# A change to a kernel

A Trainium2 kernel in Tile. Each change is traced through the code before it is run; then its result is given, and at the end why.

## The inputs

From the reference program:

~~~python
D_MODEL = 2048
BATCH = 1
SEQ = 256
DEPTH = 2
N_EVEN = (DEPTH + 1) // 2
N_ODD = DEPTH // 2
N_MEM = 256
ROPE_THETA = 500000.0
ROT_FRAC = 4
EPS = 1e-6
Q_BLOCK = 128
MLA_HEADS = 8
MLA_Q_RANK = 512
MLA_KV_RANK = 256
MLA_NOPE = 128
MLA_ROPE = 64
MLA_V = 128
MOBA_HEADS = 8
MOBA_DH = 128
MOBA_BLOCK = 256
MOBA_TOPK = 3
MOBA_QCHUNK = 32
SWA_HEADS = 16
SWA_KV_HEADS = 2
SWA_DH = 64
SWA_WINDOW = 128
DIL_HEADS = 6
DIL_DH = 128
DIL_PATTERNS = ((128, 1), (512, 4), (2048, 16))
MEM_HEADS = 4
MEM_DH = 128
MEMQ_W = MEM_HEADS * MEM_DH
EVEN_VW = MLA_HEADS * MLA_V + MOBA_HEADS * MOBA_DH + MEMQ_W
EVEN_SPLITS = (MLA_Q_RANK, MLA_KV_RANK, MLA_ROPE, 3 * MOBA_HEADS * MOBA_DH, MEMQ_W, EVEN_VW)
EVEN_IN = sum(EVEN_SPLITS)
ODD_VW = SWA_HEADS * SWA_DH + DIL_HEADS * DIL_DH + MEMQ_W
ODD_SPLITS = ((SWA_HEADS + 2 * SWA_KV_HEADS) * SWA_DH, 3 * DIL_HEADS * DIL_DH, MEMQ_W, ODD_VW)
ODD_IN = sum(ODD_SPLITS)
GRID_W = 64
CTX_LEN = 256
N_MIXERS = 2
N_LRU = (DEPTH + 1) // 2
def setup_inputs(seed=0):
    out = dict(first_inputs(seed))
    for name, value in second_inputs(seed + 1).items():
        if name != "x":
            out[name + "_2"] = value
    return out
def setup_inputs(seed=0):
    import zlib
    import numpy as np
    out = dict(_drawn_inputs(seed))
    spreads = {}
    factors = {'ev_norm_g': 8.0,
     'ev_q_norm_g': 8.0,
     'ev_kv_norm_g': 8.0,
     'ev_mem_norm_g': 8.0,
     'od_norm_g': 8.0,
     'od_sinks': 33.362,
     'od_mem_norm_g': 8.0,
     'final_norm_g': 2.807,
     'lru_conv_b_2': 3.117,
     'lru_gate_b_2': 25.695,
     'att_q_norm_2': 8.0,
     'att_k_norm_2': 8.0,
     'att_lambda_2': 6.981,
     'att_subln_2': 4.822}
    for name, (base, spread) in spreads.items():
        noise = np.random.default_rng([zlib.crc32(name.encode()), seed]).standard_normal(out[name].shape)
        drawn = base * np.exp(spread * noise) if base else spread * noise
        out[name] = __import__('jax').numpy.asarray(drawn.astype(out[name].dtype))
    for name, factor in factors.items():
        out[name] = (out[name] * factor).astype(out[name].dtype)
    return out
~~~

## The kernel

This version passes the check below. Parts that the changes do not touch are left out, as marked.

~~~python
import math
import numpy as np
import concourse.bass as bass
import concourse.tile as tile
from concourse import mybir
F32 = mybir.dt.float32
F32R = mybir.dt.float32r
BF16 = mybir.dt.bfloat16
I32 = mybir.dt.int32
AF = mybir.ActivationFunctionType
ALU = mybir.AluOpType
AX = mybir.AxisListType
P = 128
T = 256
D = 2048
KT = 16
EPS = 1e-6
RAW, MRAW, LATER, AHEAD, AHEAD2 = 4, 2, 0, 1000, 1000
FILL = [2, 2, 2, 1, 2, 2, 2, 1, 1, 2, 3]
HB = 8
SWAP16 = [(i + 16) % 32 for i in range(32)]
SWAP8 = [i + 8 if i < 8 else i - 8 if i < 16 else i for i in range(32)]
# ... lines 23 to 29 stand in the diff
for _name, _w in _VEC:
    _VOFF[_name] = (_n, _n + _w)
    _n += _w
NVEC = _n
class Stream:
# ... lines 35 to 38 left out
    def block(self, i):
        c, j = divmod(i, self.per)
        if c != self.cur:
            self.h, self.l = self.k.load_split(self.ap[c], self.pool)
            self.cur = c
        s = slice(j * self.width, (j + 1) * self.width)
        return self.h[:, s], self.l[:, s]
class Kern:
# ... lines 47 to 49 left out
    def load_split(self, src, pool=None):
        nc = self.nc
        n = src.shape[1]
        raw = self.wp.tile([P, n], F32, tag="raw", bufs=RAW, name="raw")
        nc.sync.dma_start(raw, src)
        if pool is None:
            h = self.wp.tile([P, n], F32R, tag="wh", bufs=3, name="wh")
            l = self.wp.tile([P, n], F32R, tag="wl", bufs=3, name="wl")
        else:
            h, l = (pool.tile([P, n], F32R, tag=t, bufs=1, name=t) for t in ("gh", "gl"))
        with self.tc.high_priority(offset=AHEAD):
            nc.scalar.activation(h, raw, AF.Copy)
            nc.vector.tensor_sub(l, raw, h.bitcast(F32))
        return h, l
    def ps(self, tag, shape=(P, 512)):
        bufs = {"A": 4, "S": 2, "B": 2}[tag]
        return self.pp.tile(list(shape), F32, tag=tag, bufs=bufs, name="ps" + tag)
    def vec(self, name, i=None, n=1):
        o, e = _VOFF[name]
        return self.vecs[:, o:e] if i is None else self.vecs[:, o + i:o + i + n]
# ... lines 70 to 73 left out
    def big(self, shape, name):
        return self.yp.tile(list(shape), F32, tag="y", bufs=16, name=name)
# ... lines 76 to 80 left out
    def proj(self, st, u, acts, n=T):
        p = self.ps("A")
        kt = len(acts)
        for k in range(kt):
            wh, wl = st.block(u * kt + k)
            xh, xl = acts[k]
            self.mm3(p[:, 0:n], wh, wl, xh, xl, k == 0, k == kt - 1)
        return p
    def proj_tok(self, st, g, acts, width, ready=None):
        ps = [self.ps("A"), self.ps("A")]
        kt = len(acts) or KT
        for k in range(kt):
            if ready is not None:
                ready(k)
            wh, wl = st.block(g * kt + k)
            xh, xl = acts[k]
            for t in range(2):
                s = slice(t * P, (t + 1) * P)
                self.mm3(ps[t][:, 0:width], xh[:, s], xl[:, s], wh, wl, k == 0, k == kt - 1)
        return ps
    def scaled_split(self, x2, gcols):
# ... lines 102 to 104 left out
        for i in range(2):
            nc.scalar.activation(h[:, i], x2[:, i], AF.Copy, scale=gcols[i])
            nc.vector.scalar_tensor_tensor(l[:, i], x2[:, i], gcols[i], hf[:, i], ALU.mult, ALU.subtract)
        return [(h[:, i], l[:, i]) for i in range(2)]
    def plain_split(self, y2):
        nc = self.nc
        h, l = self.act_pair()
        nc.scalar.activation(h, y2, AF.Copy)
        nc.vector.tensor_sub(l, y2, h.bitcast(F32))
        return [(h[:, i], l[:, i]) for i in range(2)]
    def sq_acc(self, acc, x, first, scale=1.0):
# ... lines 116 to 119 left out
            s = self.gp.tile([P, T], F32, tag="sq", bufs=2, name="sq")
            nc.scalar.activation(s, x, AF.Square, scale=scale)
            nc.vector.tensor_add(acc, acc, s)
    def sq_last(self, x, scale=1.0):
        s = self.gp.tile([P, T], F32, tag="sq", bufs=2, name="sq")
        self.nc.scalar.activation(s, x, AF.Square, scale=scale)
# ... lines 126 to 128 left out
    def rsqrt(self, y, v, w):
        nc = self.nc
        with self.tc.high_priority(offset=AHEAD2):
            nc.vector.tensor_scalar(y.bitcast(I32), v.bitcast(I32), 1, 0x7FFFFFFF, ALU.logical_shift_right, ALU.bitwise_xor)
            nc.vector.tensor_scalar_mul(y, y, 2.0 ** -65 / 1.4735)
            for _ in range(3):
                nc.vector.tensor_mul(w, y, y)
                nc.vector.scalar_tensor_tensor(w, w, -0.5, v, ALU.mult, ALU.mult)
                nc.vector.scalar_tensor_tensor(y, w, 1.5, y, ALU.add, ALU.mult)
    def col_sums(self, out, accs):
        for t in range(2):
            for i, acc in enumerate(accs):
                self.nc.tensor.matmul(out[:, t:t + 1], acc[:, t * P:(t + 1) * P], self.ones[:, 0:1],
                                      start=i == 0, stop=i == len(accs) - 1)
    def spread(self, out, col):
        self.nc.tensor.transpose(out, col.broadcast_to([P, P]), self.ident)
    def small(self):
        return self.gp.tile([P, 3, 12], F32, tag="small", bufs=4, name="small")
    def rstd(self, accs, n, pool, tag, bufs):
        nc = self.nc
        p = self.ps("S")
        self.col_sums(p, accs)
        r = pool.tile([P, T + 2], F32, tag=tag, bufs=bufs, name="rstd")
        sm = self.small()
# ... lines 153 to 159 left out
    def rope(self, out, p, c, s, rows, mask, tmp):
        nc = self.nc
        nc.vector.tensor_mul(out, p, c)
        nc.vector.stream_shuffle(tmp[0:rows], p[0:rows], mask)
        nc.vector.tensor_mul(tmp[0:rows], tmp[0:rows], s[0:rows])
        nc.vector.tensor_add(out[0:rows], out[0:rows], tmp[0:rows])
# ... lines 166 to 176 left out
    def mod_steps(self):
        nc = self.nc
        for i in range(2):
            for lo, hi in ((0, 16), (16, 24)):
                rs = 1 if i and lo else 2
                for q in range(4):
                    cb = self.gp.tile([P, 2, 512], F32, tag="cb", bufs=1, name="cb")
                    nc.sync.dma_start(cb, self.crow[q].unsqueeze(0).broadcast_to([P, 2, 512]))
                    for pair in range(lo, hi):
                        raw = self.wp.tile([P, 2, 512], F32, tag="mraw", bufs=MRAW, name="mraw")
                        nc.sync.dma_start(raw, self.a["mod_w"][i, q, pair])
                        with self.tc.high_priority(offset=-LATER):
                            for o in range(2):
                                for r in range(rs):
                                    junk = self.gp.tile([P, 512], BF16, tag="junk", bufs=1, name="junk")
                                    nc.vector.scalar_tensor_tensor(
                                        junk, raw[:, o], 1.0, cb[:, r], ALU.mult, ALU.mult,
                                        accum_out=self.part[:, 2 * pair + o, r, q:q + 1])
# ... lines 195 to 200 left out
    def fill(self, n):
        self.due += n
        while self.done + 1 <= self.due + 1e-6:
            self.done += 1
            next(self.filler, None)
    def fill_to(self, n):
        self.due = max(self.due, n)
        self.fill(0)
    def softmax_cols(self, S, P_, cuts, scale, tp, sink=None, mult=None):
        nc = self.nc
        st = tp.tile([P, 8], F32, tag="st", bufs=4, name="st")
# ... lines 212 to 215 left out
        for t, (c0, c1) in enumerate(cuts):
            nc.scalar.activation(P_[:, c0:c1], S[:, c0:c1], AF.Exp, bias=nb[:, t:t + 1], scale=scale,
                                 accum_out=None if mult is not None else l[:, t:t + 1])
# ... lines 219 to 233 left out
        for qt, (c0, c1) in enumerate(self.CAUSAL):
# ... lines 235 to 237 left out
    def pt_causal(self, P_, tp):
# ... lines 239 to 242 left out
        pt = tp.tile([P, 512], F32, tag="pt", bufs=2, name="pt")
# ... lines 244 to 255 left out
        nc.scalar.activation(th, g, AF.Tanh, scale=0.5)
# ... lines 257 to 259 left out
        self.ys = [self.big([P, 2, T], f"y{j}") for j in range(n)]
    def y_put(self, u, o, sg):
        self.nc.vector.scalar_tensor_tensor(self.ys[u // 2][:, u % 2], o, 0.5, sg, ALU.mult, ALU.mult)
    def mem_kv(self, name, stk, stv, tp, rb):
        nc = self.nc
        acc = self.new_acc()
        acts = []
        def ready(k):
# ... lines 268 to 270 left out
                raw = self.wp.tile([P, HB * 128], F32, tag="raw", bufs=RAW, name="raw")
# ... lines 272 to 280 left out
        ps = self.proj_tok(stv, 0, acts, 512, ready)
# ... lines 282 to 288 left out
    def mem_head(self, h, q, km, vm, tp):
        nc = self.nc
        S = self.ps("S")
        for t in range(2):
            nc.tensor.matmul(S[:, t * T:(t + 1) * T], q[:, t * P:(t + 1) * P], km[h // 2][:, h % 2], start=True, stop=True)
        P_ = tp.tile([P, 512], F32, tag="P", bufs=2, name="Pm")
        self.softmax_cols(S, P_, ((0, T), (T, 2 * T)), 128 ** -0.5, tp)
        t_ = self.ps("B")
        for kt in range(2):
# ... lines 298 to 300 left out
        pt = tp.tile([P, 512], F32, tag="pt", bufs=2, name="ptm")
        nc.scalar.activation(pt, t_, AF.Copy)
        o = self.ps("B")
        for kt in range(2):
# ... lines 305 to 308 left out
        acts = []
# ... lines 310 to 319 left out
    def layer0(self):
        nc, tc = self.nc, self.tc
        S = lambda n, w=128: Stream(self, self.a[n], w)
        with tc.tile_pool(name="t0", bufs=2) as tp:
# ... lines 324 to 331 left out
            tabs = tp.tile([P, 4, T], F32, tag="tabs", bufs=1, name="tabs")
# ... lines 333 to 343 left out
            st = S("ev_a")
# ... lines 345 to 361 left out
            kpe, kp, tmp = (tp.tile([P, T], F32, tag=t, bufs=b, name=t) for t, b in (("kpe", 1), ("tmp", 2), ("tmp", 2)))
# ... lines 363 to 366 left out
            stv = S("ev_vb", 512)
# ... lines 368 to 392 left out
            for h in range(8):
                qk = []
                for i in range(2):
# ... lines 396 to 398 left out
                    tmp = tp.tile([P, T], F32, tag="tmp", bufs=2, name="tmp")
                    self.rope(t, p[:, 0:T], tabs[:, 0], tabs[:, 1], 32, SWAP16, tmp)
                    qk.append(t)
                Sp = self.ps("S")
                self.scores_causal(Sp, [qk], mask)
                P_ = tp.tile([P, 512], F32, tag="P", bufs=2, name="P")
                self.softmax_cols(Sp, P_, self.CAUSAL, 128 ** -0.5, tp)
                pt = self.pt_causal(P_, tp)
# ... lines 407 to 412 left out
            stk, stv, stq = S("ev_uk"), S("ev_uv", 512), S("ev_uq")
# ... lines 414 to 418 left out
            for h in range(8):
                if h % 2 == 0:
                    qr = tp.tile([P, T], F32, tag="qr", bufs=2, name="qr")
                    p = self.proj(stq, h // 2 * 3, aq)
                    tmp = tp.tile([P, T], F32, tag="tmp", bufs=2, name="tmp")
# ... lines 424 to 430 left out
                Sp = self.ps("S")
                s = slice(64 * (h % 2), 64 * (h % 2) + 64)
                self.scores_causal(Sp, [(qn, kn), (qr[s], kpe[s])], mask)
                P_ = tp.tile([P, 512], F32, tag="P", bufs=2, name="P")
                self.softmax_cols(Sp, P_, self.CAUSAL, 192 ** -0.5, tp)
                pt = self.pt_causal(P_, tp)
# ... lines 437 to 447 left out
    def layer1(self, acts, acc):
        nc, tc = self.nc, self.tc
        S = lambda n, w=128: Stream(self, self.a[n], w)
        with tc.tile_pool(name="t1", bufs=2) as tp:
# ... lines 452 to 455 left out
            mult = tp.tile([P, 384], F32, tag="mult", bufs=1, name="mult")
# ... lines 457 to 459 left out
            tabs = rt
            for i in range(4):
                nc.vector.tensor_mul(tabs[:, i], rt[:, i], R)
            st = S("od_a")
# ... lines 464 to 467 left out
            tmp = tp.tile([P, T], F32, tag="tmp", bufs=2, name="tmp")
# ... lines 469 to 479 left out
                raw = self.wp.tile([P, HB * 128], F32, tag="raw", bufs=RAW, name="raw")
# ... lines 481 to 503 left out
            for pr in range(8):
# ... lines 505 to 507 left out
                tmp = tp.tile([P, T], F32, tag="tmp", bufs=2, name="tmp")
                self.rope(q, p[:, 0:T], tabs[:, 2], tabs[:, 3], P, SWAP8, tmp)
                pts = []
                for i in range(2):
                    s = slice(64 * i, 64 * i + 64)
                    Sp = self.ps("S")
                    self.scores_causal(Sp, [(q[s], kc[s])], masks[:, 0])
                    P_ = tp.tile([P, 512], F32, tag="P", bufs=2, name="P")
# ... lines 516 to 524 left out
            for h in range(6):
                qk = []
                for i in range(2):
# ... lines 528 to 530 left out
                    tmp = tp.tile([P, T], F32, tag="tmp", bufs=2, name="tmp")
                    self.rope(t, p[:, 0:T], tabs[:, 0], tabs[:, 1], 32, SWAP16, tmp)
                    qk.append(t)
                Sp = self.ps("S")
                self.scores_causal(Sp, [qk], masks[:, 1])
                P_ = tp.tile([P, 512], F32, tag="P", bufs=2, name="P")
                self.softmax_cols(Sp, P_, self.CAUSAL, 128 ** -0.5, tp, mult=mult)
                pt = self.pt_causal(P_, tp)
# ... lines 539 to 574 left out
    def lru(self, yacts):
        nc, tc = self.nc, self.tc
        S = lambda n, w=128: Stream(self, self.a[n], w)
        acts2 = [self.act_pair() for _ in range(KT)]
        with tc.tile_pool(name="t2", bufs=2) as tp:
# ... lines 580 to 593 left out
            p = self.ps("S")
            self.col_sums(p[:, 0:2], [accx, last[0]])
            self.col_sums(p[:, 2:4], [accg, last[1]])
            sm = self.small()
# ... lines 598 to 602 left out
            p = self.ps("S")
            for i in range(4):
                self.spread(p[:, i * P:(i + 1) * P], y[:, i:i + 1])
            r0, r = self.new_acc(), tp.tile([P, T], F32, tag="T", bufs=7, name="r")
# ... lines 607 to 614 left out
            flat = lambda h: h.rearrange("p a t -> p (a t)")
# ... lines 616 to 618 left out
            nc.vector.tensor_scalar_mul(gb, self.vec("gate_b"), 0.5)
            st, sg_ = S("lru_a"), Stream(self, self.a["lru_g"], 128, tp)
            cw = self.vec("conv_w")
            hs = {}
            first = [self.ps("A"), self.ps("A")]
            blocks = [st.block(i) for i in range(2 * KT)]
            for half in range(2):
                for i in range(2):
                    for k in range(KT):
                        h, l = acts2[k]
                        wh, wl = blocks[i * KT + k]
# ... lines 630 to 632 left out
            def chan(j):
# ... lines 634 to 654 left out
                for d in range(2):
                    ts = []
                    for g in range(2):
                        pg = self.ps("SB"[d])
                        wh, wl = sg_.block(4 * j + 2 * d + g)
                        self.mm3(pg, wh, wl, xh, xl, True, True)
                        t_ = tp.tile([P, 512], F32, tag="T", bufs=7, name="T")
# ... lines 662 to 665 left out
                    m = tp.tile([P, 512], F32, tag="T", bufs=7, name="m")
                    e = tp.tile([P, 512], F32, tag="T", bufs=7, name="e")
                    c4, c8 = (cf[:, z, d * KT + j:d * KT + j + 1] for z in range(2))
                    nc.scalar.activation(m, tr, AF.Tanh, scale=c4, bias=c4)
                    nc.scalar.activation(e, tr, AF.Exp, scale=c4, bias=c4)
                    nc.scalar.activation(tr, tr, AF.Exp, scale=c8, bias=c8)
                    nc.vector.scalar_tensor_tensor(tr, tr, 1.0, m, ALU.add, ALU.mult)
                    nc.scalar.activation(tr, tr, AF.Sqrt, scale=-0.25)
                    nc.vector.scalar_tensor_tensor(ti, ti, 1.0, xc, ALU.add, ALU.mult)
                    nc.vector.tensor_mul(ti, ti, tr)
                    if d == 0:
                        nc.vector.tensor_tensor_scan(h, e, ti, 0.0, ALU.mult, ALU.add)
                    else:
                        for a in range(2):
                            rv = lambda z: z[:, a * T:(a + 1) * T][:, ::-1]
                            nc.vector.tensor_tensor_scan(rv(m), rv(e), rv(ti), 0.0 if a == 0 else m[:, 0:1],
                                                         ALU.mult, ALU.add)
                        nc.vector.tensor_add(h, h, m)
            def gate(j):
                nonlocal u
                p = self.proj(st, u, acts, 512)
                u += 1
                th = tp.tile([P, 512], F32, tag="T", bufs=7, name="th")
                nc.scalar.activation(th, p, AF.Tanh, scale=0.5)
                nc.vector.scalar_tensor_tensor(th, th, 1.0, p, ALU.add, ALU.mult)
                nc.vector.scalar_tensor_tensor(hs[j], hs[j], 0.5, th, ALU.mult, ALU.mult)
            for kind, j in LRU_ORDER:
                chan(j) if kind == "u" else gate(j)
                if kind == "g":
                    nc.vector.scalar_tensor_tensor(xk(j), xk(j), gf[:, j:j + 1], r0, ALU.mult, ALU.mult)
                self.fill(FILL[8])
            yacts = []
            for j in range(KT):
                h, l = (flat(z) for z in self.act_pair())
                nc.scalar.activation(h, hs[j], AF.Copy)
                nc.vector.tensor_sub(l, hs[j], h.bitcast(F32))
                yacts.append((h, l))
        return yacts
    def lru_coef(self, tp):
        nc = self.nc
        lam = self.vec("lam")
        cf = self.cp.tile([P, 2, 32], F32, name="cf")
        w = tp.tile([P, 4, 32], F32, tag="T", bufs=7, name="cfw")
        a, s, s2, r = (w[:, i] for i in range(4))
        nc.scalar.activation(a, lam, AF.Abs)
        nc.scalar.activation(a, a, AF.Exp, scale=-1.0)
# ... lines 712 to 720 left out
        nc.vector.tensor_scalar(a, lam, -1.0, 0.0, ALU.mult, ALU.max)
        nc.vector.scalar_tensor_tensor(r, r, 2.0, a, ALU.mult, ALU.add)
# ... lines 723 to 725 left out
    def diff(self, cx, accx, accc):
        nc, tc = self.nc, self.tc
        S = lambda n, w=128: Stream(self, self.a[n], w)
        lam_init = 0.8 - 0.6 * math.exp(-0.3)
        acts2 = [self.act_pair() for _ in range(KT)]
        with tc.tile_pool(name="t3", bufs=2) as tp:
            g2 = self.vec("n2_g", 16, 16)
            p = self.ps("S")
            self.col_sums(p[:, 0:2], accx)
            self.col_sums(p[:, 2:4], accc)
            sm = self.small()
            v, w, y = (sm[:, i, 0:4] for i in range(3))
            nc.vector.tensor_scalar(v, p[:, 0:4], 1.0 / D, EPS, ALU.mult, ALU.add)
            self.rsqrt(y, v, w)
            p = self.ps("S")
            for i in range(4):
                self.spread(p[:, i * P:(i + 1) * P], y[:, i:i + 1])
            r = tp.tile([P, 2 * T], F32, tag="R", bufs=1, name="r")
            nc.scalar.activation(r, p, AF.Copy)
            self.fill_to(161)
            Al, Bl = self.mod_cols(1, 0, g2)
            Ac, Bc = self.mod_cols(1, 1, g2)
            for k in range(KT):
                self.mod_prep(acts2, 0, [k], lambda k: self.xs[k // 2][:, k % 2], r[:, 0:T], Al, Bl, tp, "e", 4)
                self.mod_prep(acts2, 1, [k], lambda k: cx[k // 2][:, k % 2], r[:, T:2 * T], Ac, Bc, tp, "e", 4)
            res = self.dp.tile([P, 8, 2 * T], F32, name="res")
            for j in range(8):
                nc.sync.dma_start(res[:, j], flat_(self.xs[j]))
# ... lines 754 to 763 stand in the diff
            nl = self.cp.tile([P, 4], F32, name="nl")
            nc.vector.tensor_mul(w[:, 0], lv[:, 0:64], lv[:, 64:128])
            nc.vector.tensor_mul(w[:, 1], lv[:, 128:192], lv[:, 192:256])
            nc.vector.tensor_reduce(nl[:, 0:2], w, AX.X, ALU.add)
            nc.scalar.activation(nl[:, 0:2], nl[:, 0:2], AF.Exp)
            nc.vector.tensor_sub(nl[:, 2:3], nl[:, 1:2], nl[:, 0:1])
            nc.vector.tensor_scalar_add(nl[:, 2:3], nl[:, 2:3], -lam_init)
# ... lines 771 to 839 stand in the diff
                    Sc = [self.ps("S"), self.ps("S")]
                    for c in range(2):
# ... lines 842 to 854 stand in the diff
                    nc.vector.tensor_mul(sm[:, 5:6], sm[:, 5:6], neglam)
                    nc.vector.tensor_scalar_mul(es[1], es[1], sm[:, 5:6])
                    nc.vector.scalar_tensor_tensor(es[0], es[0], sm[:, 4:5], es[1], ALU.mult, ALU.add)
                    t_ = self.ps("B")
                    for kt in range(4):
                        s = slice(kt * P, (kt + 1) * P)
                        nc.tensor.transpose(t_[:, s], es[0][:, s], self.ident)
# ... lines 862 to 882 stand in the diff
                u += 1
                th = tp.tile([P, T], F32, tag="th", bufs=1, name="th")
# ... lines 885 to 902 stand in the diff
            for j in range(8):
                self.xs[j] = self.xp.tile([P, 2, T], F32, tag="x", bufs=8, name="x")
                nc.sync.dma_start(flat_(self.xs[j]), res[:, j])
        return yacts
    def main(self):
        nc, tc = self.nc, self.tc
        S = lambda n, w=128: Stream(self, self.a[n], w)
        cp = self.cp
        self.ident = cp.tile([P, P], F32, name="ident")
        self.identb = cp.tile([P, P], BF16, name="identb")
        self.halves = cp.tile([P, P], F32, name="halves")
# ... lines 914 to 921 left out
        acc, acts = self.new_acc(), []
        def each0(u, x):
            self.sq_acc(acc, x, u == 0)
            if u % 2:
                acts.extend(self.scaled_split(self.xs[u // 2], [self.vec("od_g", u - 1), self.vec("od_g", u)]))
# ... lines 927 to 931 left out
        self.fill_to(97)
        cx = self.load_ctx()
        accx, accc = self.new_acc(), self.new_acc()
        st = S("lru_wo")
        for u in range(KT):
            p = self.proj(st, u, yacts, 512)
            x, c = self.xs[u // 2][:, u % 2], cx[u // 2][:, u % 2]
            nc.vector.scalar_tensor_tensor(x, p[:, T:512], self.mod_gate(0, 0, u), x, ALU.mult, ALU.add)
            nc.vector.scalar_tensor_tensor(c, p[:, 0:T], self.mod_gate(0, 1, u), c, ALU.mult, ALU.add)
            if u < KT - 1:
                self.sq_acc(accx, x, u == 0)
                self.sq_acc(accc, c, u == 0)
                self.fill(FILL[9])
            else:
                accx, accc = [accx, self.sq_last(x)], [accc, self.sq_last(c)]
# ... lines 947 to 953 stand in the diff
            x = self.xs[u // 2][:, u % 2]
            nc.vector.scalar_tensor_tensor(x, p[:, 0:T], self.mod_gate(1, 0, u), x, ALU.mult, ALU.add)
            nc.sync.dma_start(self.out[u], x)
    def dump_x(self):
        for u in range(KT):
# ... lines 959 to 966 stand in the diff
        LRU_ORDER.append(("u", _j + 2))
    LRU_ORDER.append(("g", _j))
def body(tc, a, out, dump=None):
    k = Kern(tc, a, out)
    k.dump = dump
    with tc.tile_pool(name="cp", bufs=1) as cp, \
            tc.tile_pool(name="wp", bufs=4) as wp, \
            tc.tile_pool(name="ap", bufs=16) as ap, \
            tc.tile_pool(name="yp", bufs=16) as yp, \
            tc.tile_pool(name="xp", bufs=8) as xp, \
            tc.tile_pool(name="gp", bufs=2) as gp, \
            tc.tile_pool(name="dp", bufs=1, space=bass.MemoryType.DRAM) as dp, \
            tc.tile_pool(name="pp", bufs=2, space=bass.MemoryType.PSUM) as pp:
        k.cp, k.wp, k.ap_, k.yp, k.xp, k.gp, k.dp, k.pp = cp, wp, ap, yp, xp, gp, dp, pp
        k.main()
def _units(w, cols=None):
    if cols is not None:
        w = w[:, cols]
    k, n = w.shape
    b = w.reshape(k // P, P, n // P, P).transpose(2, 0, 1, 3).reshape(-1, HB, P, P)
    return np.ascontiguousarray(b.transpose(0, 2, 1, 3)).reshape(-1, P, HB * P)
def _wide(w, width):
    k, n = w.shape
    per = HB * P // width
    b = w.reshape(k // P, P, n // width, width).transpose(2, 0, 1, 3).reshape(-1, per, P, width)
    return np.ascontiguousarray(b.transpose(0, 2, 1, 3)).reshape(-1, P, per * width)
def _feat(x):
    t, f = x.shape
    return np.ascontiguousarray(x.T.reshape(f // P, P, t).transpose(1, 0, 2)).reshape(P, -1)
def _cols(v):
    v = np.asarray(v)
    return v.reshape(-1, v.shape[-1] // P, P).transpose(2, 0, 1).reshape(P, -1)
def _rng(*spans):
    return np.concatenate([np.arange(a, b) for a, b in spans])
def _rope_tables():
    f32 = np.float32
    t = np.arange(T, dtype=f32)
    def ang(rot):
        inv = f32(1.0) / (f32(500000.0) ** (np.arange(0, rot, 2, dtype=f32) / f32(rot)))
        return (t[None, :] * inv.astype(f32)[:, None]).astype(f32)
    def fill(rows):
        c, s = np.ones((P, T), f32), np.zeros((P, T), f32)
        for p, (a, sign) in rows.items():
            c[p], s[p] = np.cos(a), sign * np.sin(a)
        return c, s
    a = ang(32)
    r128 = fill({**{i: (a[i], -1) for i in range(16)}, **{16 + i: (a[i], 1) for i in range(16)}})
    a = ang(64)
    rows = {}
    for h in range(2):
        for i in range(32):
            rows[64 * h + 32 * (i // 16) + i % 16] = (a[i], -1)
            rows[64 * h + 32 * (i // 16) + 16 + i % 16] = (a[i], 1)
    rmla = fill(rows)
    a = ang(16)
    rows = {}
    for h in range(2):
        for i in range(8):
            rows[64 * h + i] = (a[i], -1)
            rows[64 * h + 8 + i] = (a[i], 1)
# ... lines 1027 to 1042 stand in the diff
    d = q - k
    def lay(m):
        return np.concatenate([m[0:P, 0:P], m[P:T, 0:T]], 1)
    n = ((d >= 0) & (d <= 128)).astype(np.float32) + ((d >= 0) & (d % 4 == 0)) + ((d >= 0) & (d % 16 == 0))
    neg = lambda ok: np.where(lay(ok), 0.0, -1e30).astype(ml_dtypes.bfloat16)
    causal, swa, dil = neg(d >= 0), neg((d >= 0) & (d < 128)), neg(n > 0)
    return causal, np.ascontiguousarray(np.stack([swa, dil], 1)), lay(n).astype(np.float32)
def _layout(x):
    import ml_dtypes
    a = {}
    g = lambda n: np.asarray(x[n])
    a["x"], a["mem"], a["ctx"] = _feat(g("x")[0]), _feat(g("mem")[0]), _feat(g("ctx_2")[0])
    a["ident"] = np.eye(P, dtype=np.float32)
    a["identb"] = np.eye(P).astype(ml_dtypes.bfloat16)
# ... lines 1057 to 1064 stand in the diff
        "ev_mem_g": _cols(g("ev_mem_norm_g")), "ev_g": _cols(g("ev_norm_g")), "q_g": _cols(g("ev_q_norm_g")),
        "kv_g": _cols(g("ev_kv_norm_g")), "od_mem_g": _cols(g("od_mem_norm_g")), "od_g": _cols(g("od_norm_g")),
        "fin_g": _cols(g("final_norm_g")[None]), "n2_g": _cols(g("norm_g_2")),
# ... lines 1068 to 1076 stand in the diff
    pe = _rng((0, 16), (32, 48), (16, 32), (48, 64))
    cols = [_rng((0, 768)), 768 + pe, 768 + pe]
    gates = [4416 + 2048 + P * h for h in range(4)] + [4416 + 1024 + P * h for h in range(8)] + \
        [4416 + P * h for h in range(8)]
    units = []
    pend = None
    for i in range(20):
        if i < 4:
            units.append(3904 + P * i)
        elif i < 12:
            units += [832 + P * (i - 4), 832 + 1024 + P * (i - 4)]
        if pend is not None:
            units.append(gates[pend])
        pend = i
    units.append(gates[pend])
    cols += [np.arange(c, c + P) for c in units]
    a["ev_a"] = _units(w, np.concatenate(cols))
    a["ev_vb"] = _wide(w[:, 832 + 2048:832 + 3072], 512)
    wu = g("ev_w_uq")[0]
    cols = []
    for pr in range(4):
        h0, h1 = 192 * 2 * pr, 192 * (2 * pr + 1)
        cols += [h0 + 128 + pe, h1 + 128 + pe, np.arange(h0, h0 + P), np.arange(h1, h1 + P)]
    a["ev_uq"] = _units(wu, np.concatenate(cols))
    wk = g("ev_w_ukv")[0]
    a["ev_uk"] = _units(wk, _rng(*[(256 * h, 256 * h + P) for h in range(8)]))
    a["ev_uv"] = _wide(wk[:, _rng(*[(256 * h + P, 256 * h + 256) for h in range(8)])], 512)
    for n in ("ev", "od"):
        wm = g(n + "_w_mem_kv")[0]
        a[n + "_mem_k"], a[n + "_mem_v"] = _units(wm[:, 0:512]), _wide(wm[:, 512:1024], 512)
    a["ev_wo"] = _units(g("ev_w_out")[0][np.concatenate([np.arange(c - 4416, c - 4416 + P) for c in gates])])
    w = g("od_w_in")[0]
    pair = lambda p, o: _rng((o + 64 * p, o + 64 * p + 64), (o + 64 * (p + 8), o + 64 * (p + 8) + 64))
    span = lambda a, b: [np.arange(c, c + P) for c in range(a, b, P)]
    gates = span(4096 + 1792, 6400) + [pair(p, 4096) for p in range(8)] + span(4096 + 1024, 4096 + 1792)
    cols = [np.arange(1024, 1152)]
    pend = None
    for i in range(18):
        if i < 4:
            c = 3584 + P * i
            cols.append(np.arange(c, c + P))
        elif i < 12:
            cols.append(pair(i - 4, 0))
        else:
            c = 1280 + P * (i - 12)
            cols += [np.arange(c, c + P), np.arange(c + 768, c + 768 + P)]
        if pend is not None:
            cols.append(gates[pend])
        pend = i
    cols.append(gates[pend])
    a["od_a"] = _units(w, np.concatenate(cols))
    wv = w[:, _rng((1152, 1280), (1280 + 1536, 1280 + 2304))]
    a["od_v0"], a["od_v1"] = _wide(wv[:, 0:512], 512), _wide(wv[:, 512:896], 384)
    a["od_wo"] = _units(g("od_w_out")[0][np.concatenate(gates) - 4096])
    w = g("lru_w_in_2")[0]
    a["lru_a"] = _units(w, np.concatenate([np.arange(P) + P * j + (0 if kd == "u" else D) for kd, j in LRU_ORDER]))
    gw = g("lru_gate_w_2")[0].transpose(2, 3, 0, 1, 4)
# ... lines 1134 to 1143 stand in the diff
    w = g("mod_w_2").transpose(0, 2, 1).reshape(2, 24, 2, P, 4, 512)
    a["mod_w"] = np.ascontiguousarray(w.transpose(0, 4, 1, 3, 2, 5))
    return a
def kernel(**inputs):
# ... lines 1148 to 1153 left out
    out = nc.dram_tensor("out_0_dram", (KT, P, T), F32, kind="ExternalOutput").ap()
# ... lines 1155 to 1158 left out
    return np.ascontiguousarray(y.reshape(D, T).T).reshape(1, T, D)
~~~

## The check

Each version is built for the chip and then run in the instruction-level simulator with its race detector on. The run must end, and the outputs must be finite and agree with the reference within bounds. A version can fail by a data race, a semaphore race, a deadlock, NaN or inf, wrong values, a read of memory that it has not written, or a refusal by the build. The simulator fills memory that was never written with NaN and refuses most reads of bytes that still belong to an earlier tile. Tile gives a tile its slot at its first write; tiles of one tag take their slots in the order in which the code first writes them, while other ready work may be reordered; a deadlock over slots is found when the kernel is built.

## Change 1, to the kernel above

~~~diff
--- before.py
+++ after.py
@@ -23,7 +23,7 @@
 _VEC = [
     ("ev_mem_g", 16), ("ev_g", 16), ("q_g", 4), ("kv_g", 2), ("od_mem_g", 16), ("od_g", 16),
     ("fin_g", 16), ("n2_g", 32), ("mod_b", 96), ("conv_w", 64), ("conv_b", 16),
-    ("gate_b", 64), ("lam", 32), ("att_qg", 1), ("att_kg", 1), ("att_qgs", 1), ("att_kgs", 1), ("subln", 1),
+    ("gate_b", 64), ("lam", 32), ("subln", 1),
     ("sinks", 16),
 ]
 _VOFF, _n = {}, 0
@@ -754,10 +754,12 @@
             flat = lambda h: h.rearrange("p a t -> p (a t)")
             acts = [(flat(h), flat(l)) for h, l in acts2]
             lat = [(h[:, 0], l[:, 0]) for h, l in acts2]
-            tb = tp.tile([P, 4, T], F32, tag="tb", bufs=1, name="tb")
+            tb = tp.tile([P, 4, 2, 64], F32, tag="tb", bufs=1, name="tb")
             nc.sync.dma_start(tb, self.a["rope2"])
-            for i, n in enumerate(("att_qg", "att_qgs", "att_kg", "att_kgs")):
-                nc.vector.tensor_scalar_mul(tb[:, i], tb[:, i], self.vec(n))
+            gq = tp.tile([P, 4, 64], F32, tag="gq", bufs=1, name="gq")
+            nc.sync.dma_start(gq, self.a["gains"])
+            nc.vector.tensor_mul(tb, tb, gq.unsqueeze(2).broadcast_to([P, 4, 2, 64]))
+            kg = gq[:, 2]
             lv = tp.tile([P, 256], F32, tag="e", bufs=4, name="lv")
             nc.sync.dma_start(lv, self.a["lamv"])
             w = tp.tile([P, 2, 64], F32, tag="e", bufs=4, name="lamw")
@@ -771,69 +773,87 @@
             neglam = nl[:, 2:3]
             nc.vector.tensor_scalar_mul(nl[:, 3:4], self.vec("subln"), 1.0 - lam_init)
             gsub = nl[:, 3:4]
-            st, stv = S("att_a"), S("att_v", 256)
+            st, stq, stk, stv = S("att_g"), S("att_q", 256), S("att_k", 256), S("att_v", 256)
             u = 0
             self.y_pairs(8)
             half = lambda c: slice(64 * c, 64 * c + 64)
-            def values(h):
-                ps = [self.ps("A"), self.ps("A")]
+            def tokens(sw, j, n):
+                ps = [self.ps("A") for _ in range(n)]
                 for k in range(KT):
-                    wh, wl = stv.block(h // 2 * KT + k)
+                    wh, wl = sw.block(j * KT + k)
                     xh, xl = acts[k]
-                    for t in range(4):
+                    for t in range(2 * n):
                         s = slice(t * P, (t + 1) * P)
                         o = ps[t // 2][:, t % 2 * T:(t % 2 + 1) * T]
                         self.mm3(o, xh[:, s], xl[:, s], wh, wl, k == 0 and t % 2 == 0, k == KT - 1 and t % 2 == 1)
+                return ps
+            def values(j):
                 vt = [self.big([P, 2, T], f"v{i}") for i in range(2)]
-                for i in range(2):
-                    nc.scalar.activation(flat(vt[i]), ps[i], AF.Copy)
+                for v, p in zip(vt, tokens(stv, j, 2)):
+                    nc.scalar.activation(flat(v), p, AF.Copy)
                 return vt
-            def queries_keys():
-                nonlocal u
-                p = self.proj(st, u, lat)
-                q = tp.tile([P, T], F32, tag="q", bufs=1, name="q")
-                tmp = tp.tile([P, T], F32, tag="tmp", bufs=2, name="tmp")
-                sq = tp.tile([P, T], F32, tag="sqq", bufs=1, name="sqq")
-                nc.scalar.activation(sq, p[:, 0:T], AF.Square)
-                self.rope(q, p[:, 0:T], tb[:, 0], tb[:, 1], P, SWAP16, tmp)
-                qs = self.xp.tile([P, 2, T], F32R, tag="x", bufs=8, name="qs")
-                for c in range(2):
-                    nc.scalar.activation(qs[half(c), c], q[half(c)], AF.Copy)
-                    nc.vector.tensor_sub(qs[half(1 - c), c], q[half(c)], qs[half(c), c].bitcast(F32))
-                p = self.proj(st, u + 1, acts, 512)
-                u += 2
-                sk = tp.tile([P, 512], F32, tag="sqk", bufs=1, name="sqk")
-                nc.scalar.activation(sk, p, AF.Square)
-                kk = tp.tile([P, 512], F32, tag="kk", bufs=1, name="kk")
-                tmp = tp.tile([P, T], F32, tag="tmp", bufs=2, name="tmp")
-                nc.scalar.activation(kk[:, T:512], p[:, T:512], AF.Copy, scale=self.vec("att_kg"))
-                self.rope(kk[:, 0:T], p[:, 0:T], tb[:, 2], tb[:, 3], P, SWAP16, tmp)
-                pc = self.ps("S")
-                for t in range(6):
-                    z = sq[:, t * P:(t + 1) * P] if t < 2 else sk[:, (t - 2) * P:(t - 1) * P]
-                    nc.tensor.matmul(pc[:, 2 * t:2 * t + 2], z, self.halves[:, 0:P:64], start=True, stop=True)
-                rr = tp.tile([P, 3, 12], F32, tag="rr", bufs=3, name="rr")
-                v, w, y = (rr[:, i] for i in range(3))
-                nc.vector.tensor_scalar(v, pc[:, 0:12], 1.0 / 64, EPS, ALU.mult, ALU.add)
+            comps = lambda z: z.rearrange("p (t c f) -> p t c f", t=2, f=64)
+            def normed(ps, tabs):
+                rr = tp.tile([P, 3, 16], F32, tag="rr", bufs=2, name="rr")
+                n = 8 * len(ps)
+                v, w, y = (rr[:, i, 0:n] for i in range(3))
+                zs = []
+                for i, (p, tab) in enumerate(zip(ps, tabs)):
+                    z = tp.tile([P, 512], F32, tag="kk", bufs=3, name="z")
+                    nc.scalar.activation(z, p, AF.Square)
+                    nc.vector.tensor_reduce(v[:, 8 * i:8 * i + 8], z.rearrange("p (c f) -> p c f", f=64), AX.X, ALU.add)
+                    z4, p4 = comps(z), comps(p)
+                    if tab is None:
+                        nc.vector.tensor_mul(z4, p4, kg.unsqueeze(1).unsqueeze(1).broadcast_to([P, 2, 4, 64]))
+                    else:
+                        c, s = (tb[:, tab + a].unsqueeze(2) for a in range(2))
+                        nc.vector.tensor_mul(z4, p4, c.broadcast_to([P, 2, 4, 64]))
+                        tmp = tp.tile([P, 512], F32, tag="tmp", bufs=1, name="tmp")
+                        t4 = comps(tmp)
+                        for a, b in ((0, 32), (32, 0)):
+                            nc.vector.tensor_mul(t4[:, :, :, a:a + 32], p4[:, :, :, b:b + 32],
+                                                 s[:, :, :, a:a + 32].broadcast_to([P, 2, 4, 32]))
+                        nc.vector.tensor_add(z, z, tmp)
+                    zs.append(z)
+                nc.vector.tensor_scalar(v, v, 1.0 / 64, EPS, ALU.mult, ALU.add)
                 self.rsqrt(y, v, w)
-                wide = tp.tile([P, 4, 2, 64], F32, tag="e", bufs=4, name="wide")
-                nc.scalar.activation(wide, y[:, 4:12].rearrange("p (t c) -> p t c", c=2).unsqueeze(3).broadcast_to([P, 4, 2, 64]),
-                                     AF.Copy)
-                pk = self.ps("S")
-                for t in range(4):
-                    nc.tensor.transpose(pk[:, t * P:(t + 1) * P], wide[:, t].rearrange("p c f -> p (c f)"), self.ident)
-                nc.vector.tensor_mul(kk, kk, pk)
-                ks = [self.xp.tile([P, 512], F32R, tag="x", bufs=8, name=f"ks{c}") for c in range(2)]
-                kl = self.xp.tile([P, 512], F32R, tag="x", bufs=8, name="kl")
-                kh = tp.tile([P, 512], F32R, tag="e", bufs=4, name="kh")
-                nc.scalar.activation(kh, kk, AF.Copy)
-                nc.vector.tensor_sub(kl, kk, kh.bitcast(F32))
-                for c in range(2):
-                    for i in range(2):
-                        nc.scalar.activation(ks[c][half(i)], kk[half(c)], AF.Copy)
-                return (qs, y), (ks, kl)
-            def attend(h, vt, q, k):
-                (qs, rq), (ks, kl) = q, k
+                for i, z in enumerate(zs):
+                    z3 = z.rearrange("p (c f) -> p c f", f=64)
+                    nc.vector.tensor_mul(z3, z3, y[:, 8 * i:8 * i + 8].unsqueeze(2).broadcast_to([P, 8, 64]))
+                return zs
+            def turned(zs, h):
+                p = self.ps("S")
+                for t in range(2 * len(zs)):
+                    z = zs[t // 2][:, t % 2 * T + h * P:t % 2 * T + (h + 1) * P]
+                    nc.tensor.transpose(p[:, t * P:(t + 1) * P], z, self.ident)
+                return p
+            def queries(j):
+                zs = normed(tokens(stq, j, 1), (0,))
+                qs = []
+                for h in range(2):
+                    p = turned(zs, h)
+                    q = self.xp.tile([P, 2, T], F32R, tag="x", bufs=8, name="qs")
+                    for c in range(2):
+                        nc.scalar.activation(q[half(c), c], p[half(c), 0:T], AF.Copy)
+                        nc.vector.tensor_sub(q[half(1 - c), c], p[half(c), 0:T], q[half(c), c].bitcast(F32))
+                    qs.append(q)
+                return qs
+            def keys(j):
+                zs = normed(tokens(stk, j, 2), (2, None))
+                out = []
+                for h in range(2):
+                    p = turned(zs, h)
+                    kh = tp.tile([P, 512], F32R, tag="e", bufs=4, name="kh")
+                    kl = self.xp.tile([P, 512], F32R, tag="x", bufs=8, name="kl")
+                    nc.scalar.activation(kh, p, AF.Copy)
+                    nc.vector.tensor_sub(kl, p, kh.bitcast(F32))
+                    ks = [self.xp.tile([P, 512], F32R, tag="x", bufs=8, name=f"ks{c}") for c in range(2)]
+                    for c in range(2):
+                        for i in range(2):
+                            nc.scalar.activation(ks[c][half(i)], kh[half(c)].bitcast(F32), AF.Copy)
+                    out.append((ks, kl))
+                return out
+            def attend(h, vt, qs, ks, kl):
                 o = self.ps("B")
                 for qt in range(2):
                     t = slice(qt * P, (qt + 1) * P)
@@ -842,13 +862,11 @@
                         nc.tensor.matmul(Sc[c], qs[:, c, t], ks[c], start=True, stop=False)
                         nc.tensor.matmul(Sc[c], qs[half(c), c, t], kl[half(c)], start=False, stop=True)
                     sm = tp.tile([P, 8], F32, tag="sm", bufs=3, name="sm")
-                    rr = rq[:, 2 * qt:2 * qt + 2]
                     es = []
                     for c in range(2):
                         nc.vector.tensor_reduce(sm[:, c:c + 1], Sc[c], AX.X, ALU.max, negate=True)
-                        nc.vector.tensor_mul(sm[:, c:c + 1], sm[:, c:c + 1], rr[:, c:c + 1])
                         e = tp.tile([P, 512], F32, tag="e", bufs=4, name="e")
-                        nc.scalar.activation(e, Sc[c], AF.Exp, scale=rr[:, c:c + 1], bias=sm[:, c:c + 1],
+                        nc.scalar.activation(e, Sc[c], AF.Exp, bias=sm[:, c:c + 1],
                                              accum_out=sm[:, 2 + c:3 + c])
                         es.append(e)
                     nc.vector.reciprocal(sm[:, 4:6], sm[:, 2:4])
@@ -862,21 +880,21 @@
                     pt = tp.tile([P, 512], F32, tag="pt", bufs=2, name="pt")
                     nc.scalar.activation(pt, t_, AF.Copy)
                     for kt in range(4):
-                        nc.tensor.matmul(o[:, t], vt[kt // 2][:, kt % 2, h % 2 * P:(h % 2 + 1) * P],
-                                         pt[:, kt * P:(kt + 1) * P], start=kt == 0, stop=kt == 3)
-                on = self.ys[h // 2][:, h % 2]
-                nc.scalar.activation(on, o[:, 0:T], AF.Copy)
-                so = tp.tile([P, T], F32, tag="so", bufs=1, name="so")
-                nc.scalar.activation(so, o[:, 0:T], AF.Square)
-                po = self.ps("S")
-                self.col_sums(po, [so])
+                        nc.tensor.matmul(o[:, t], pt[:, kt * P:(kt + 1) * P],
+                                         vt[kt // 2][:, kt % 2, h % 2 * P:(h % 2 + 1) * P], start=kt == 0, stop=kt == 3)
                 sm = self.small()
                 v, w, y = (sm[:, i, 0:2] for i in range(3))
-                nc.vector.tensor_scalar(v, po[:, 0:2], 1.0 / P, EPS, ALU.mult, ALU.add)
+                on = tp.tile([P, T], F32, tag="on", bufs=2, name="on")
+                for qt in range(2):
+                    t = slice(qt * P, (qt + 1) * P)
+                    nc.scalar.activation(on[:, t], o[:, t], AF.Square, accum_out=v[:, qt:qt + 1])
+                nc.vector.tensor_scalar(v, v, 1.0 / P, EPS, ALU.mult, ALU.add)
                 self.rsqrt(y, v, w)
-                for t in range(2):
-                    self.spread(po[:, T + t * P:T + (t + 1) * P], y[:, t:t + 1])
-                nc.vector.scalar_tensor_tensor(on, on, gsub, po[:, T:2 * T], ALU.mult, ALU.mult)
+                for qt in range(2):
+                    t = slice(qt * P, (qt + 1) * P)
+                    nc.scalar.activation(on[:, t], o[:, t], AF.Copy, scale=y[:, qt:qt + 1])
+                    nc.tensor.transpose(o[:, T + qt * P:T + (qt + 1) * P], on[:, t], self.ident)
+                nc.scalar.activation(self.ys[h // 2][:, h % 2], o[:, T:2 * T], AF.Copy, scale=gsub)
             def gate(h):
                 nonlocal u
                 p = self.proj(st, u, lat)
@@ -885,18 +903,22 @@
                 nc.scalar.activation(th, p[:, 0:T], AF.Tanh, scale=0.5)
                 nc.vector.scalar_tensor_tensor(th, th, 1.0, p[:, 0:T], ALU.add, ALU.mult)
                 self.y_put(h, self.ys[h // 2][:, h % 2], th)
-            vt = {}
-            for i in range(17):
+            for i in range(18):
+                j = i // 2
                 if i < 16:
                     if i % 2 == 0:
-                        vt[i // 2] = values(i)
-                    new = queries_keys()
-                if i >= 1:
-                    attend(i - 1, vt[(i - 1) // 2], *nxt)
+                        vt, qs = values(j), queries(j)
+                    else:
+                        ks = keys(j)
+                if i >= 2:
+                    h = i % 2
+                    attend(i - 2, pv, pq[h], *pk[h])
                     self.fill(FILL[10])
                 for h in GATES.get(i, ()):
                     gate(h)
-                nxt = new
+                if i % 2:
+                    pv, pq, pk = vt, qs, ks
+            self.fill_to(193)
             yacts = []
             for j in range(8):
                 yacts += self.plain_split(self.ys[j])
@@ -947,7 +969,6 @@
         if self.dump == 2:
             return self.dump_x()
         yacts = self.diff(cx, accx, accc)
-        self.fill_to(193)
         st = S("att_wo")
         for u in range(KT):
             p = self.proj(st, u, yacts)
@@ -959,8 +980,8 @@
             self.nc.sync.dma_start(self.out[u], self.xs[u // 2][:, u % 2])
 def flat_(h):
     return h.rearrange("p a t -> p (a t)")
-GATES = {i: [i - 4] for i in range(4, 16)}
-GATES[16] = [12, 13, 14, 15]
+GATES = {i: [i - 6] for i in range(6, 16)}
+GATES.update({16: [10, 11, 12], 17: [13, 14, 15]})
 LRU_ORDER = [("u", 0), ("u", 1)]
 for _j in range(16):
     if _j + 2 < 16:
@@ -1027,16 +1048,11 @@
     rswa = fill(rows)
     inv = (f32(10000.0) ** (-np.arange(16, dtype=f32) / f32(16))).astype(f32)
     rc = [np.repeat(np.arange(T // 64), 64).astype(f32), np.tile(np.arange(64), T // 64).astype(f32)]
-    rows = {}
-    for c in range(2):
-        for ax in range(2):
-            for f in range(16):
-                an = (rc[ax] * inv[f]).astype(f32)
-                rows[c * 64 + ax * 32 + f] = (an, -1)
-                rows[c * 64 + ax * 32 + 16 + f] = (an, 1)
-    ax = fill(rows)
+    an = np.concatenate([r[:, None] * inv for r in rc], 1).astype(f32)
+    c, s = (np.concatenate([z, y], 1).reshape(2, P, 64).transpose(1, 0, 2)
+            for z, y in ((np.cos(an), np.cos(an)), (-np.sin(an), np.sin(an))))
     st = lambda *z: np.ascontiguousarray(np.stack(z, 1)).astype(f32)
-    return (st(*r128, *rmla), st(*r128, *rswa), st(ax[0] * f32(0.125), ax[1] * f32(0.125), *ax))
+    return (st(*r128, *rmla), st(*r128, *rswa), st(c * f32(0.125), s * f32(0.125), c, s))
 def _masks():
     import ml_dtypes
     q, k = np.arange(T)[:, None], np.arange(T)[None, :]
@@ -1057,8 +1073,6 @@
     a["halves"] = np.kron(np.eye(2), np.ones((64, 64))).astype(np.float32)
     a["rope0"], a["rope1"], a["rope2"] = _rope_tables()
     a["mask_causal"], a["mask1"], a["mult"] = _masks()
-    sw = np.concatenate([np.arange(32 * b, 32 * b + 32)[SWAP16] for b in range(2)])
-    two = lambda v: np.concatenate([v, v])[:, None]
     qg, kg = g("att_q_norm_2")[0], g("att_k_norm_2")[0]
     rep = lambda v: np.broadcast_to(v.reshape(1, -1), (P, v.size))
     parts = {
@@ -1068,9 +1082,12 @@
         "mod_b": _cols(g("mod_b_2")),
         "conv_w": _cols(g("lru_conv_w_2")[0]), "conv_b": _cols(g("lru_conv_b_2")),
         "gate_b": g("lru_gate_b_2")[0].transpose(3, 0, 1, 2).reshape(P, -1), "lam": _cols(g("lru_lambda_2")[0]),
-        "att_qg": two(qg), "att_kg": two(kg), "att_qgs": two(qg[sw]), "att_kgs": two(kg[sw]),
         "subln": g("att_subln_2")[0][:, None], "sinks": rep(g("od_sinks")[0]),
     }
+    turn = np.arange(64).reshape(2, 2, 16).transpose(1, 0, 2).reshape(-1)
+    qg, kg = qg[turn], kg[turn]
+    a["gains"] = np.ascontiguousarray(np.broadcast_to(
+        np.stack([qg, np.roll(qg, 32), kg, np.roll(kg, 32)]), (P, 4, 64)))
     a["lamv"] = np.ascontiguousarray(rep(g("att_lambda_2")[0]))
     a["vecs"] = np.ascontiguousarray(np.concatenate([parts[n] for n, _ in _VEC], 1))
     w = g("ev_w_in")[0]
@@ -1134,10 +1151,9 @@
     a["lru_g"] = np.ascontiguousarray(gw).reshape(-1, P, 4 * P)
     a["lru_wo"] = _units(g("lru_w_out_2")[0])
     w = g("att_w_in_2")[0]
-    starts = []
-    for i in range(17):
-        starts += ([P * i, D + P * i] if i < 16 else []) + [3 * D + P * h for h in GATES.get(i, ())]
-    a["att_a"] = _units(w, np.concatenate([np.arange(c, c + P) for c in starts]))
+    cols = (np.arange(32)[:, None] * 64 + turn).reshape(-1)
+    a["att_q"], a["att_k"] = _wide(w[:, cols], 256), _wide(w[:, D + cols], 256)
+    a["att_g"] = _units(w[:, 3 * D:])
     a["att_v"] = _wide(w[:, 2 * D:3 * D], 256)
     a["att_wo"] = _units(g("att_w_out_2")[0])
     a["crow"] = np.concatenate([g("c_2"), g("c_ctx_2")[None]], 0)
~~~

### Trace

1. The hunks, in the diff's order.
 - `_VEC` loses `att_qg`, `att_kg`, `att_qgs` and `att_kgs`.
 - `tb` becomes `[P, 4, 2, 64]`. New tag `gq` is loaded from `gains` and multiplied into `tb`. `kg = gq[:, 2]`.
 - `att_a` splits into `att_g`, `att_q` and `att_k`.
 - `values` is rebuilt on `tokens`. `queries_keys` becomes `normed`, `turned`, `queries` and `keys`. Tags touched: PSUM `A`, `S`; SBUF `rr` (2), `kk` (3), `tmp` (1), `e` (4), `x` (8).
 - `attend` drops the per-row scale from Exp, swaps the operands of the value product, and normalises token-wise through `on` and a transpose into `o[:, T:2T]`.
 - The loop goes from 17 to 18 trips, with heads handled in pairs and attended two trips later. `fill_to(193)` moves inside `diff`, and `GATES` shifts.
 - The host side changes the rope2 layout, `gains`, the `turn` permutation and the weight layouts.

2. Names and host bytes. Nothing printed still calls `self.vec("att_...")`, and `parts` loses the same four names. `rope2` is a stack of four `[P, 2, 64]` arrays, which makes `[P, 4, 2, 64]` and matches `tb`. `gains` is `[P, 4, 64]` and matches `gq`. Table rows are q cos, q sin, k cos, k sin; gains are q, rolled q, k, rolled k. `turn` sends (axis, half, f) to (half, axis, f), so the rotation partner is 32 away, as `((0, 32), (32, 0))` uses it. Consistent.

3. Is `tokens` right for one tile? With n = 1, t is 0 and 1, `s` covers columns 0 to 255 of the flattened activation, and the outputs are columns 0:256 and 256:512 of one bank. Start is given only for t = 0, k = 0. The Trainium skill's PSUM page says `first_mm` clears the bits of the whole 2 KiB bank, so t = 1 overwrites at k = 0 and accumulates after. Stream index: `att_q` has width 256 and 4 blocks a row, and block j*16+k runs from 0 to 127 over 8 column groups of 16. Sound.

4. Operands in `normed`. `z` is `[P, 512]`, reduced to 8 sums. `p4` is `[P, 2, 4, 64]` in PSUM, and its partner `c` is SBUF, `[P, 2, 1, 64]` broadcast. One PSUM input per Vector instruction, so legal. `v` has n = 8 or 16 columns, every one written by the reductions before `tensor_scalar` reads it. `tmp` is fully written by its two halves.

5. Space. Removed or replaced bytes per partition: tb 4096, q 1024, tmp 2048, sqq 1024, sqk 2048, kk 2048, rr 432, so 1024, a total of 13744. New: tb 2048, gq 1024, rr 384, kk 6144, tmp 2048, on 2048, a total of 13696. No growth here.

6. `attend` tail. The value product now gives `o[token, feature]`: lhsT is `pt` (keys by tokens) and rhs is `vt` (keys by features). Squares are summed into `v` by `accum_out`, and `on` is then overwritten with the scaled row. The transposes go to `o[:, T:2T]` of the same bank, after the accumulation groups in `o[:, 0:T]` are complete and read. `gsub` is per feature, which is the partition after the turn. No fault found.

7. Slots of tag `x`, 8 in all. `queries(j)` first writes 2 tiles (`qs` for h = 0 and 1). `keys(j)` first writes `kl`, `ks0` and `ks1` for each of two heads, 6 tiles. One pair therefore takes 2 + 6 = 8. The earlier `xs` tiles are stored into `res`, so they release. After trip i = 0 there are 2 live tiles, and after i = 1 there are 8 live, filling the tag.

8. Does any of the 8 free before the ninth is wanted? Trip i = 2 runs `vt, qs = values(j), queries(j)` with j = 1, and only afterwards `attend(i - 2, pv, pq[h], *pk[h])`. The readers of pair 0 are `attend(0)` on trip 2, which frees 4 tiles, and `attend(1)` on trip 3, which frees the other 4. Apart from the preparation itself, nothing else reads them. So the ninth `x` tile, `qs` of head 2, can be written only when `attend(0)` has run its score matmuls.

9. Can `attend(0)` run ahead of the blocked write, given that other ready work may be reordered? Its scores need `Sc = [self.ps("S"), self.ps("S")]`. Tag `S` has 2 slots. In code order the `S` tiles on trip 2 are `turned(zs, 0)`, `turned(zs, 1)`, then Sc[0] and Sc[1]. First writes of a tag keep that order.
 - `turned(zs, 0)` takes an `S` slot. It is released after `nc.scalar.activation(q[half(c), c], p[half(c), 0:T], AF.Copy)` and the subtracts, which write the ninth `x` tile.
 - `turned(zs, 1)` takes the other `S` slot. It is released after the tenth `x` tile is written.
 - Sc[0] wants a third slot.

10. The cycle is closed: Sc[0] waits for an `S` slot held by `turned(zs, 0)`; that tile waits for its reader, which waits for an `x` slot; the `x` slots wait for `attend(0)`, which waits for Sc[0]. Could `turned(zs, 1)` be held back to leave a slot? No, because Sc[0] may not be written before it.

11. Is the count a misreading of the passing code? There each head takes `qs`, two `ks` and `kl`, 4 tiles. With one head being attended and the next being prepared, 8 fit exactly. The new order keeps a whole pair (8) while the next pair starts, and on trip 3, before `attend(1)`, it would want 8 - 4 + 2 + 6 = 12. Both the pool and every tile call still say `bufs=8`.

12. Tag `y` for comparison: 8 `ys` plus 2 `v` tiles for each of two pairs makes 12 of 16. `kk` holds at most 2 from `keys` with 3 slots. Neither adds a stop.

13. Weighing. The arithmetic, layouts and operands examined hold together. The slot cycle between `x` and `S` on trip i = 2 exists whatever the scheduler picks, and it is met when the kernel is built, before any value is computed. The forecast is a deadlock over tile slots.

Verdict before the run: it deadlocks (chance of passing: 4 in 100).

### Result

The version deadlocked.

~~~text
DeadlockException: Deadlock detected!
Tile qs_19977 (needed by I-19978, InstActivation from kernel.py::837) is waiting for a slot of tag 'x' of pool 'xp' (bufs=8); all of that tag's slots are held by kl_19585, kl_19600, ks0_19588, ks0_19603, ks1_19589, ks1_19604, qs_19321, qs_19329.
Tile psS_19991 (needed by I-19993, InstMatmult from kernel.py::862) is waiting for a slot of tag 'S' of pool 'pp' (bufs=2); all of that tag's slots are held by psS_19974, psS_19982.
Tile z_21155 (needed by I-21156, InstActivation from kernel.py::803) is waiting for a slot of tag 'kk' of pool 't3' (bufs=3); all of that tag's slots are held by z_20305, z_20313, z_20801.
Tile psA_21309 (needed by I-21317, InstMatmult from kernel.py::78) is waiting for a slot of tag 'A' of pool 'pp' (bufs=4); all of that tag's slots are held by psA_20459, psA_20460, psA_20936, psA_20937.
Tile wh_21475 (needed by I-21477, InstActivation from kernel.py::61) is waiting for a slot of tag 'wh' (without tag= or offset=, a tile's tag is its name) of pool 'wp' (bufs=3); all of that tag's slots are held by wh_21313, wh_21367, wh_21421.
Tile raw_21620 (needed by I-21621, InstDMACopy from kernel.py::54) is waiting for a slot of tag 'raw' (without tag= or offset=, a tile's tag is its name) of pool 'wp' (bufs=4); all of that tag's slots are held by raw_21473, raw_21530, raw_21560, raw_21590.
If the tiles on a line above must be live at the same time, raise bufs= for their tag or give some of them another tag.
  line 1171, in kernel: with tile.TileContext(nc) as tc:
~~~

## Trying a fix

Steps 8 to 10 found it: the waiting `qs_19977` is the ninth `x` tile, `psS_19974` and `psS_19982` are the two `turned` tiles, and `psS_19991` is `Sc[0]`. The repair must place `attend(i - 2)` before the next preparation; 12 `x` slots would cost space.

~~~diff
--- before.py
+++ after.py
@@ -906,4 +906,8 @@
             for i in range(18):
                 j = i // 2
+                if i >= 2:
+                    h = i % 2
+                    attend(i - 2, pv, pq[h], *pk[h])
+                    self.fill(FILL[10])
                 if i < 16:
                     if i % 2 == 0:
@@ -911,8 +915,4 @@
                     else:
                         ks = keys(j)
-                if i >= 2:
-                    h = i % 2
-                    attend(i - 2, pv, pq[h], *pk[h])
-                    self.fill(FILL[10])
                 for h in GATES.get(i, ()):
                     gate(h)
~~~

On an even trip `attend` frees 4 of 8 `x` tiles before `queries` takes 2; on an odd trip it leaves 2 before `keys` takes 6, so the count peaks at 8. `Sc` now precedes `turned` in tag `S`. The `y` count stays at 12, and no tile is added. The saved `pv`, `pq` and `pk` still name the earlier pair. What remains is a fault in values or a race that the deadlock hid; the layouts recount correctly. Chance of passing: 86 in 100.

The patched version passed the check.

The pass confirms that the cycle was over tile slots and that the change's arithmetic holds in the simulator; the patched version was not run on a chip. It cures the fault. It gives up writing the next pair's `x` tiles before `attend(i - 2)` in code order, which 8 slots could not serve. "The repair must place" is too strong: with the tags and slots as they are, `values(j)` or the `normed` work could stay ahead.

## Why change 1 failed

The deciding rule, that tiles of one tag are first written in code order, comes from the check's description. It leaves reordering no way to put the attention's score tiles ahead of the turned ones. Before the change, preparing one head ahead took 4 of the 8 slots of tag `x` and left 4 for the head being attended, so each new head could follow a released one.

On a chip. The build stops while the instructions are being ordered, so no program exists and nothing reaches a chip.

The trace in hindsight. Steps 7 to 10 decided the case and hold. The recounts of 13744 against 13696 bytes in step 5 and of 12 in step 11 agree with the code. Step 12 looks at `kk` only as filled by `keys`; the message shows all 3 slots held, likely by work queued behind the cycle, and the pass with 3 slots shows that the tag was enough. Step 6 is wrong on one point of order: the transpose for `qt` 0 comes in code order before the scaled Copy that reads `o[:, P:2 * P]`, so not all of `o[:, 0:T]` has been read for the last time. This is harmless, because the transpose writes other columns of the bank and Tile serializes a same-bank pair of two engines within one tile. The layouts, operands and new normalisation of steps 2 to 6, which the deadlock kept from running, ran in the patched version and passed the check.

To carry over. When production is regrouped, as here from one head to a pair, count the tag's live tiles at the first write of the next group, before its consumer in code order. Then check whether that consumer needs a slot of any tag whose earlier tiles wait on the full one.
